# A change to a kernel

A Trainium2 kernel in Tile. Each change is traced through the code before it is run; then its result is given, and at the end why.

## The inputs

From the reference program:

~~~python
D_MODEL = 1024
BATCH = 1
SEQ = 256
DEPTH = 2
MLA_HEADS = 4
QK_NOPE_DIM = 128
QK_ROPE_DIM = 64
QK_HEAD_DIM = QK_NOPE_DIM + QK_ROPE_DIM
V_HEAD_DIM = 128
Q_LORA_RANK = 256
KV_LORA_RANK = 128
ROPE_THETA = 10000.0
SB_HEADS = 4
SB_HEAD_DIM = 128
D_FF = 2816
CONV_WIDTH = 3
BLOCK_Q = 128
SUB = 16
N_SUB = BLOCK_Q // SUB
EPS = 1e-6
N_MOD = 6
MLA_WIDTH = MLA_HEADS * V_HEAD_DIM
SB_WIDTH = SB_HEADS * SB_HEAD_DIM
IN_SPLITS = (Q_LORA_RANK, KV_LORA_RANK, QK_ROPE_DIM, SB_WIDTH, SB_WIDTH, SB_WIDTH, D_MODEL, D_MODEL)
D_IN = sum(IN_SPLITS)
IN_SPLIT_POINTS = [sum(IN_SPLITS[:i + 1]) for i in range(len(IN_SPLITS) - 1)]
GRID_W = 64
CTX_LEN = 256
HEAD_DIM = 64
N_HEADS_A = 8
N_KV_A = 2
N_HEADS_B = 8
N_KV_B = 2
BRANCH_WIDTH = 512
CONV_K = 3
WINDOW = 128
Q_BLOCK = 128
N_BRANCH = 3
N_EXPERTS = 16
EXPERT_HIDDEN = 1024
CAPACITY_FACTOR = 2
ROPE_BASE = 10000.0
NEG_INF = -1e30
KV_A = N_KV_A * HEAD_DIM
KV_B = N_KV_B * HEAD_DIM
KV_END = 2 * KV_A + 2 * KV_B
def setup_inputs(seed=0):
    out = dict(first_inputs(seed))
    for name, value in second_inputs(seed + 1).items():
        if name != "x":
            out[name + "_2"] = value
    return out
def setup_inputs(seed=0):
    import zlib
    import numpy as np
    out = dict(_drawn_inputs(seed))
    spreads = {}
    factors = {'g_norm1': 7.918,
     'b_in': 6.365,
     'g_q_lat': 8.0,
     'g_kv_lat': 8.0,
     'g_q_head': 8.0,
     'g_k_head': 8.0,
     'g_norm2': 5.15,
     'b_conv': 5.183,
     'ctx_2': 2.939,
     'g_mix_2': 5.053,
     'g_ffn_2': 17.013,
     'qg_a_2': 38.721,
     'kg_a_2': 37.868,
     'qg_b_2': 50.464,
     'kg_b_2': 58.255,
     'sink_b_2': 8.0}
    for name, (base, spread) in spreads.items():
        noise = np.random.default_rng([zlib.crc32(name.encode()), seed]).standard_normal(out[name].shape)
        drawn = base * np.exp(spread * noise) if base else spread * noise
        out[name] = __import__('jax').numpy.asarray(drawn.astype(out[name].dtype))
    for name, factor in factors.items():
        out[name] = (out[name] * factor).astype(out[name].dtype)
    return out
~~~

## The kernel

This version passes the check below. Parts that the changes do not touch are left out, as marked.

~~~python
import math
from contextlib import ExitStack
import numpy as np
import concourse.bass as bass
import concourse.tile as tile
from concourse import mybir
F32 = mybir.dt.float32
F32R = mybir.dt.float32r
I32 = mybir.dt.int32
AF = mybir.ActivationFunctionType
OP = mybir.AluOpType
AX = mybir.AxisListType
PSUM = bass.MemoryType.PSUM
P = 128
S = 256
D = 1024
KT = D // P
DEPTH = 2
DFF = 2816
EPS = 1e-6
NEG = -1e30
N_EXP = 16
CAP = 32
GE = 4
NW = 5
N8 = 6
GAP = 1
K4E = 2
DIRECT = [2, 0, 6, 6]
N4 = 5
NH = 3
HALVES = {"k4": ("k4", "k4"), "whl": ("wh", "wl")}
BUFS = {"k4": N4, "wh": NH, "wl": 3}
CONST_WIDTHS = [
# ... lines 35 to 39 left out
CONST_SIZE = [sum(w for _, w in g) for g in CONST_WIDTHS]
CONST_START = [sum(CONST_SIZE[:i]) for i in range(4)]
NCONST = CONST_SIZE[0] + max(CONST_SIZE[1:3])
CONST_AT = {}
# ... lines 44 to 48 left out
NFIRST = 2 * P + 5
# ... lines 50 to 88 left out
    def __init__(self, kernel, x, bank=None, proj=None):
        self.kernel, self.x, self.ps, self.bank, self.proj = kernel, x, None, bank or kernel.ad, proj
# ... lines 91 to 105 left out
    def end(self, tag):
        kn = self.kernel
        return kn.rsqrt(self.ps, S, 1.0 / D, out=kn.t([P, S], tag, 1))
class Kernel:
    def __init__(self, tc, ctx, io, out, consts):
        self.tc, self.nc, self.io, self.out = tc, tc.nc, io, out
        self.n = 0
        self.one = ctx.enter_context(tc.tile_pool(name="one", bufs=1))
        self.sb = ctx.enter_context(tc.tile_pool(name="sb", bufs=1))
        self.ps = ctx.enter_context(tc.tile_pool(name="ps", bufs=1, space=PSUM))
        self.cst = self.one.tile([P, NCONST], F32, name="cst")
        self.nc.sync.dma_start(self.cst[:, :NFIRST], consts[:, :NFIRST])
        self.consts = consts
        self.rt = self.one.tile([P, 2, S], F32, name="rope")
        self.fill = []
        self.wsel = 0
        self.table, self.head, self.users, self.before = None, None, [], []
        self.hook, self.last_mm = None, None
        self.ada_tags, self.ada_tag = [], "w"
    def const_rest(self):
        n = CONST_SIZE[0] + CONST_SIZE[1]
        self.nc.sync.dma_start(self.cst[:, NFIRST:n], self.consts[:, NFIRST:n])
    def const_second(self):
        a, n = CONST_START[2], CONST_SIZE[2]
        self.nc.sync.dma_start(self.cst[:, CONST_SIZE[0]:CONST_SIZE[0] + n], self.consts[:, a:a + n])
        a, n = CONST_START[3], CONST_SIZE[3]
        self.nc.sync.dma_start(self.rt, self.consts[:, a:a + n].rearrange("p (a b) -> p a b", a=2))
    def c(self, name):
        a, w = CONST_AT[name]
        return self.cst[:, a:a + w]
    def t(self, shape, tag, bufs, dt=F32):
        self.n += 1
        return self.sb.tile(list(shape), dt, name=f"{tag}_{self.n}", tag=tag, bufs=bufs)
    def k8(self, shape, dt=F32):
        return self.t(shape, "k8", N8, dt)
    def k4(self, shape, dt=F32):
        return self.t(shape, "k4", N4, dt)
    def k2(self, shape, dt=F32):
        return self.t(shape, "k2", 4, dt)
    def k1(self, shape, dt=F32):
        return self.t(shape, "k1", 10, dt)
    def tiny(self, shape, dt=F32):
        return self.t(shape, "tiny", 16, dt)
    def wh(self, shape, dt=F32R):
        return self.t(shape, "wh", NH, dt)
    def wl(self, shape, dt=F32R):
        return self.t(shape, "wl", 3, dt)
    def mm(self, shape=(P, 512)):
        self.n += 1
        return self.ps.tile(list(shape), F32, name=f"mm_{self.n}", tag="mm", bufs=2)
    def dd(self, shape=(P, S)):
        self.n += 1
        return self.ps.tile(list(shape), F32, name=f"dd_{self.n}", tag="dd", bufs=3)
    def acc(self, shape=(P, 512)):
        self.n += 1
        return self.ps.tile(list(shape), F32, name=f"acc_{self.n}", tag="acc", bufs=3)
    def filler(self, n):
        for _ in range(n):
            if not self.fill:
                return
            self.fill.pop(0)()
    def drain(self):
        self.filler(len(self.fill))
    def wtile(self, shape, tag):
        return self.t(shape, tag, {"w": NW, "k8": N8, "pt": 2}.get(tag, 1))
    def wload(self, src, k0, nk, c0, nc_, tag="w"):
        t = self.wtile([P, nk, nc_], tag)
        self.nc.sync.dma_start(t, src[k0 * P:(k0 + nk) * P, c0:c0 + nc_].rearrange("(k p) n -> p k n", p=P))
        return t
    def wload_pairs(self, src, k0, nk, c0, nc_):
        t = self.t([P, nk, nc_], "w", NW)
        for f in range(2):
            r = f * 256 + k0 * 64
            self.nc.sync.dma_start(t[f * 64:(f + 1) * 64],
                                   src[r:r + nk * 64, c0:c0 + nc_].rearrange("(k p) n -> p k n", p=64))
        return t
    def split(self, src, h, l):
        self.nc.scalar.copy(h, src)
        self.nc.vector.tensor_tensor(l, src, h.bitcast(F32), op=OP.subtract)
    def wsplit(self, shape, parts):
        h, l = self.wh(shape), self.wl(shape)
        for src, put in parts:
            self.split(src, put(h), put(l))
        return h, l
    def wsplit1(self, src, shape):
        return self.wsplit(shape, [(src, lambda t: t)])
    def mm3(self, ps, w, x, first=True, last=True, group=False):
        ops = []
        for k in range(len(w)):
            (wh, wl), (xh, xl) = w[k], x[k]
            ops += [(wh, xh), (wh, xl), (wl, xh)]
        for i, (a, b) in enumerate(ops):
            self.last_mm = self.nc.tensor.matmul(ps, a, b, start=first and i == 0, stop=last and i == len(ops) - 1,
                                  skip_group_check=group)
    def fm(self, ps, w, x, **kw):
        wh, wl = w
        xh, xl = x
        kn = wh.shape[1]
        self.mm3(ps, [(wh[:, k], wl[:, k]) for k in range(kn)], [(xh[:, k], xl[:, k]) for k in range(kn)], **kw)
    def use_table(self, table):
        if table == self.table:
            return
        old, self.table, self.users, self.head = self.users, table, [], None
        if table == "ln_exp":
            self.head = self.nc.scalar.preload_act_table_set("natural_log_exp_and_others")
            for i in old:
                self.order(i, self.head)
        else:
            self.before = old
    def act(self, out, in_, func, **kw):
        table = {AF.Ln: "ln_exp", AF.Exp: "ln_exp", AF.Tanh: "tanh", AF.Silu: "silu", AF.Sin: "sin"}.get(func)
        if table:
            self.use_table(table)
        i = self.nc.scalar.activation(out, in_, func, **kw)
        if table:
            if self.head is None:
                self.head = i
                for j in self.before:
                    self.order(j, i)
            else:
                self.order(self.head, i)
            self.users.append(i)
        return i
    def order(self, a, b):
        a, b = (getattr(i, "ins", i) for i in (a, b))
        self.tc.add_manual_dep(b, a.name, mybir.DependencyInfo(mybir.DependencyClass.NoSync, mybir.DependencyReason.DATA),
                               reason="table order")
    def fm2(self, jobs, x):
        xh, xl = x
        for k in range(KT):
            for ps, w in jobs:
                self.mm3(ps, [(w[0][:, k], w[1][:, k])], [(xh[:, k], xl[:, k])], first=k == 0, last=k == KT - 1)
    def rsqrt(self, ps, n, scale, shape=None, out=None):
        nc = self.nc
        big = n > 256
# ... lines 241 to 248 left out
        self.act(f(y), ps, AF.Ln, bias=self.c("eps"), scale=scale)
        nc.vector.tensor_scalar(f(v), ps, scale, EPS, op0=OP.mult, op1=OP.add)
        self.act(y, y, AF.Exp, scale=-0.5)
# ... lines 252 to 256 left out
    def to_fm(self, src_dram, dst):
        nc = self.nc
        tm = self.k8([P, 2, D])
        nc.sync.dma_start(tm, src_dram.rearrange("(t p) d -> p t d", p=P))
        for t in range(2):
            for g in range(2):
                ps = self.mm((P, 4, P))
                for i in range(4):
                    k = 4 * g + i
                    nc.tensor.transpose(ps[:, i], tm[:, t, k * P:(k + 1) * P], self.c("ident"))
                nc.vector.tensor_copy(dst[:, 4 * g:4 * g + 4, t * P:(t + 1) * P], ps)
    def rows_in(self, pieces):
        r = self.t([P, P], "rows", 1)
        for row, col, src, rows, cols in pieces:
            self.nc.sync.dma_start(r[row:row + rows, col:col + cols], src.rearrange("(r c) -> r c", c=cols))
        return r
    def rows_out(self, r, n, o):
        ps = self.mm((P, P))
        self.nc.tensor.transpose(ps[:, :n], r[:n], self.c("ident")[:n, :n])
        self.nc.vector.tensor_copy(o, ps[:, :n])
        return o
    def rows_to_cols(self, n, pieces, name):
        return self.rows_out(self.rows_in(pieces), n, self.t([P, n], name, 2))
    def silu_cols(self, names, o):
        io = self.io
        r = self.rows_in([(8 * i, 0, io[n] if n == "c_ctx_2" else io[n][0], 8, P) for i, n in enumerate(names)])
        n = 8 * len(names)
        self.act(r[:n], r[:n], AF.Silu)
        return self.rows_out(r, n, o)
    def setup(self):
        self.cc1 = self.silu_cols(["c"], self.one.tile([P, 1, KT], F32, name="cc1").rearrange("p a b -> p (a b)"))[:, None, :]
        self.cs1 = self.k1([P, KT, 32])
        self.nc.vector.tensor_copy(self.cs1, self.cc1[:, 0, :, None].to_broadcast([P, KT, 32]))
        self.cs2 = self.one.tile([P, KT, 32], F32, name="cs2")
        self.x = self.one.tile([P, KT, S], F32, name="x_res")
    def setup2(self):
        t = self.cc2 = self.one.tile([P, 2, KT], F32, name="cc2")
        self.silu_cols(["c_2", "c_ctx_2"], t.rearrange("p a b -> p (a b)"))
        for s in range(2):
            self.nc.vector.tensor_copy(self.cs2[:, :, 16 * s:16 * s + 16], t[:, s, :, None].to_broadcast([P, KT, 16]))
    def rope_tables(self):
# ... lines 298 to 316 left out
        self.act(cos, b, AF.Sin, bias=self.c("halfpi"), scale=-1.0)
    def ada(self, w, cc, cs, bias, ns, direct):
        mod = self.t([P, ns, 48], "mod", 2)
        state = {}
        def bias_add(ps, c0, nj):
            for s in range(ns):
                i = bias[0][:, c0:c0 + nj]
                o = mod[:, s, c0:c0 + nj]
                if len(ps[s].shape) == 3:
                    o, i = (a.rearrange("p (g j) -> p j g", j=4) for a in (o, i))
                self.nc.vector.tensor_tensor(o, ps[s], i, op=OP.add)
# ... lines 328 to 365 left out
            def go():
                nc = self.nc
                t = self.wload(w, 2 * c, 2, 1024 * b, 1024, tag=self.ada_tag)
                if c == 0:
                    state[b] = [self.k4([P, 1024]) for _ in range(ns)]
                for j in range(2):
                    for s, a in enumerate(state[b]):
                        f = cc[:, s, 2 * c + j:2 * c + j + 1]
                        if c == 0 and j == 0:
                            nc.vector.tensor_scalar(a, t[:, j], f, None, op0=OP.mult)
                        else:
                            nc.vector.scalar_tensor_tensor(a, t[:, j], f, a, op0=OP.mult, op1=OP.add)
# ... lines 378 to 386 left out
    def ad(self):
        self.n += 1
        return self.ps.tile([P, 512], F32, name=f"ad_{self.n}", tag="mm", bufs=2)
    def stats(self, x, tag):
        st = Stats(self, x)
        for k in range(KT):
            st.add(k)
        return st.end(tag)
    def norm(self, x, a, b, r):
        for k in range(KT):
            h = self.k1([P, S])
            self.nc.vector.scalar_tensor_tensor(h, x[:, k], a[:, k:k + 1], r, op0=OP.mult, op1=OP.mult)
            yield k, h, b[:, k:k + 1]
    def norm_hl(self, x, a, b, r, tags=("hh", "hl")):
        nc = self.nc
        hh, hl = (self.t([P, KT, S], n, 2 if n == "pt" else 1, F32R) for n in tags)
        for k, h, bk in self.norm(x, a, b, r):
            self.act(hh[:, k], h, AF.Identity, bias=bk)
            nc.vector.scalar_tensor_tensor(hl[:, k], h, bk, hh[:, k].bitcast(F32), op0=OP.add, op1=OP.subtract)
        return hh, hl
    def scale_cols(self, g, sc):
        a = self.tiny([P, KT])
        self.nc.vector.scalar_tensor_tensor(a, sc, 1.0, g, op0=OP.add, op1=OP.mult)
        return a
    def half(self, src, n):
        a = self.tiny([P, n])
        self.nc.vector.tensor_scalar(a, src, 0.5, None, op0=OP.mult)
        return a
# ... lines 415 to 434 left out
    def first_layer(self, l, cols, mod, then, r):
# ... lines 436 to 440 left out
        hh, hl = h = self.norm_hl(x, self.scale_cols(c1[:, 48:56], m[:, 8:16]), m[:, 0:8], r)
        bias = lambda i: c1[:, 64 + i:65 + i]
        gates_b = self.half(c1[:, 80:96], 16)
        def proj(w, j):
            ps = self.dd()
            self.fm(ps, self.wsplit1(w[:, :, j * P:(j + 1) * P], [P, KT, P]), h)
            return ps
# ... lines 448 to 450 left out
        jobs = [(self.dd(), self.wsplit1(w[:, :, j * P:(j + 1) * P], [P, KT, P])) for j in range(2)]
# ... lines 452 to 465 left out
        ps = proj(w, 0)
        kl, sq = self.k1([P, S]), self.k1([P, S])
        self.act(kl, ps, AF.Identity, bias=bias(2))
        self.act(sq, ps, AF.Square, bias=bias(2))
# ... lines 470 to 477 left out
        ps = self.dd()
        self.fm(ps, wk, h)
        kr, krsq = self.k1([P, S]), self.k1([P, S])
        self.act(kr, ps, AF.Identity, bias=bias(3))
        self.act(krsq, ps, AF.Square, bias=bias(3))
# ... lines 483 to 486 left out
        def heads(dst, b0, c0):
            for cc in range(2):
                w = self.wload(w_in, 0, KT, c0 + 256 * cc, 256)
                for j in range(2):
                    ps = proj(w, j)
                    i = 2 * cc + j
                    self.act(dst[:, i], ps, AF.Identity, bias=bias(b0 + i))
                self.filler(1)
# ... lines 495 to 586 left out
        for g in range(2):
            wb = [self.wload(io[n][l], 0, 4, 512 * g, 512) for n in ("w_branch_mla", "w_branch_sb")]
            for j in range(4):
                i = 4 * g + j
                tt = []
                for b, y in ((0, ym), (1, ysb)):
                    ws = self.wsplit1(wb[b][:, :, j * P:(j + 1) * P], [P, 4, P])
                    ps = self.dd()
                    self.fm(ps, ws, (y[:, 0], y[:, 1]))
                    u = self.k1([P, S])
                    nc.vector.scalar_tensor_tensor(u, gt[b][:, i], 1.0, ps, op0=OP.add, op1=OP.mult)
                    tt.append(u)
                nc.vector.tensor_tensor(tt[0], tt[0], tt[1], op=OP.add)
                self.split(tt[0], mh[:, i], ml[:, i])
            self.filler(1)
        g1 = self.half(m[:, 16:24], KT)
# ... lines 603 to 608 left out
        return self.ffn(l, h, c2, c3, m[:, 40:48])
    def tokens(self, ps, w, hh, hl):
        for f in range(2):
            ws = self.wsplit1(w[:, 4 * f:4 * f + 4], [P, 4, w.shape[2]])
            for t in range(2):
                a = slice(t * P, (t + 1) * P)
                self.mm3(ps[t], [(hh[:, 4 * f + k, a], hl[:, 4 * f + k, a]) for k in range(4)],
                         [(ws[0][:, k], ws[1][:, k]) for k in range(4)], first=f == 0, last=f == 1)
    def out_proj(self, w_out, merged, gate, x, st, side=None):
        for g in range(4):
            w = self.wload(w_out, 0, KT, 256 * g, 256)
            for j in range(2):
                i = 2 * g + j
                ps = self.dd()
                self.fm(ps, self.wsplit1(w[:, :, j * P:(j + 1) * P], [P, KT, P]), merged)
                self.nc.vector.scalar_tensor_tensor(x[:, i], ps, gate[:, i:i + 1], x[:, i], op0=OP.mult, op1=OP.add)
                st.add(i)
                if side:
                    for _ in range(2 if i < 7 else 100):
                        next(side, None)
    def rope(self, q, n, cos, sin):
        nc = self.nc
        if n is None:
            ps = self.mm((P, S))
            o, u = self.k1([P, S]), self.k1([P, S])
            nc.tensor.matmul(ps, self.c("rot"), q, start=True, stop=True)
        else:
            ps = self.mm((P, n, S))
            o, u = self.k2([P, n, S]), self.k2([P, n, S])
            nc.tensor.matmul(ps, self.c("rot"), q, start=True, stop=True)
            cos, sin = (a[:, None, :].to_broadcast([P, n, S]) for a in (cos, sin))
        nc.vector.tensor_tensor(o, q, cos, op=OP.mult)
        nc.vector.tensor_tensor(u, ps, sin, op=OP.mult)
        nc.vector.tensor_tensor(o, o, u, op=OP.add)
        return o
    def mla_attention(self, hd, qn, qr, kn, krp, v, y):
        nc = self.nc
        sc = 192.0 ** -0.5
        ps = self.acc()
        for i, (o, n) in enumerate(((0, P), (P, S))):
            a = slice(i * P, (i + 1) * P)
            dst = ps[:, o:o + n]
# ... lines 651 to 655 left out
        mx, sm = self.tiny([P, 2]), self.tiny([P, 2])
        e = self.k2([P, 384])
        for i, (o, n) in enumerate(((0, P), (P, S))):
            nc.vector.reduce_max(mx[:, i:i + 1], ps[:, o:o + n], axis=AX.X)
        nc.vector.tensor_scalar(mx, mx, -sc, None, op0=OP.mult)
        for i, (o, n) in enumerate(((0, P), (P, S))):
            self.act(e[:, o:o + n], ps[:, o:o + n], AF.Exp, bias=mx[:, i:i + 1], scale=sc,
                                 accum_out=sm[:, i:i + 1])
        nc.vector.reciprocal(sm, sm)
        for i, (o, n) in enumerate(((0, P), (P, S))):
            nc.vector.tensor_scalar(e[:, o:o + n], e[:, o:o + n], sm[:, i:i + 1], None, op0=OP.mult)
        pt = self.mm()
        for i in range(3):
            nc.tensor.transpose(pt[:, i * P:(i + 1) * P], e[:, (0, 1, 2)[i] * P:(i + 1) * P], self.c("ident"))
        et = self.k2([P, 384])
        nc.scalar.copy(et, pt[:, :384])
        po = self.mm((P, S))
        b = slice(hd * P, (hd + 1) * P)
        nc.tensor.matmul(po, v[:, 0, b], et[:, 0:S], start=True, stop=False)
        nc.tensor.matmul(po[:, P:S], v[:, 1, b], et[:, S:384], start=False, stop=True)
        self.split(po, y[:, 0, hd], y[:, 1, hd])
    def sb_attention(self, hd, q, k, v, y):
        nc = self.nc
        sc = 128.0 ** -0.5
        diag = lambda t: t.rearrange("p (a b) -> p a b", b=P)[:, 0:3:2]
        both = lambda n: self.c(n)[:, None, :].to_broadcast([P, 2, P])
        ps = self.acc()
        nc.tensor.matmul(ps[:, 0:S], k[:, hd, 0:P], q[:, hd], start=True, stop=True, skip_group_check=True)
        nc.tensor.matmul(ps[:, S:384], k[:, hd, P:S], q[:, hd, P:S], start=True, stop=True, skip_group_check=True)
        z, e, sp = (self.k2([P, 384]) for _ in range(3))
        self.act(z, ps[:, :384], AF.Copy, scale=sc)
        self.act(e, ps[:, :384], AF.Abs, scale=sc)
        self.act(e, e, AF.Exp, scale=-1.0)
        self.act(e, e, AF.Ln, bias=self.c("one"))
        nc.vector.scalar_tensor_tensor(sp, z, 0.0, e, op0=OP.max, op1=OP.add)
        nc.vector.tensor_tensor(diag(sp), diag(sp), both("keep"), op=OP.mult)
# ... lines 692 to 701 left out
        nc.tensor.matmul(po[:, P:S], v[:, 1, b], z[:, S:384], start=False, stop=True)
        self.split(po, y[:, 0, hd], y[:, 1, hd])
    def ffn(self, l, h, c2, c3, gate):
        nc, io = self.nc, self.io
        up, down = io["w_up"][l], io["w_down"][l]
        NT = DFF // P
        accs = [self.acc((P, 2, S)) for _ in range(3)] + [self.mm((P, 2, S))]
        late = []
        def conv(ps, i):
            o = self.k1([P, S])
            self.act(o, ps, AF.Identity, bias=c3[:, 44 + i:45 + i], scale=c3[:, i:i + 1])
            for tap, d in ((1, 1), (0, 2)):
                nc.vector.scalar_tensor_tensor(o[:, d:], ps[:, :S - d], c2[:, 44 * tap + i:44 * tap + i + 1], o[:, d:],
                                               op0=OP.mult, op1=OP.add)
            return o
        def lower(i, w, j, g):
            def go():
                ws = self.wsplit1(w[:, j].rearrange("p (m n) -> p m n", m=KT), [P, KT, P])
                for mi in range(KT):
                    self.mm3(accs[mi // 2][:, mi % 2], [(ws[0][:, mi], ws[1][:, mi])], [g],
                             first=i == 0 and mi % 2 == 0, last=i == NT - 1, group=True)
            return go
        self.ada_tag = "k8"
        for ch in range(NT // 2):
            wa = self.wload(up, 0, KT, 256 * ch, 256)
            wv = self.wload(up, 0, KT, DFF + 256 * ch, 256)
            wd = self.wload(down, 2 * ch, 2, 0, D)
            for j in range(2):
                i = 2 * ch + j
                jobs = [(self.dd(), self.wsplit1(w[:, :, j * P:(j + 1) * P], [P, KT, P])) for w in (wa, wv)]
                if i == 0:
                    self.fm2(jobs, h)
                else:
                    self.fm(*jobs[0], h)
                a = conv(jobs[0][0], i)
                self.act(a, a, AF.Silu)
                if self.hook:
                    self.hook()
                    self.hook = None
                if i:
                    self.fm(*jobs[1], h)
                v = conv(jobs[1][0], NT + i)
                nc.vector.tensor_tensor(a, a, v, op=OP.mult)
                g = self.k1([P, S], F32R), self.k1([P, S], F32R)
                self.split(a, *g)
                late.append(lower(i, wd, j, g))
                if len(late) > 2:
                    late.pop(0)()
                self.filler(1 + j)
        self.ada_tag = "w"
        [f() for f in late]
        st = Stats(self, self.x)
        for mi in range(KT):
# ... lines 755 to 758 left out
    def cols2(self, l):
        io = self.io
        v = lambda n: io[n + "_2"][l]
        pieces = [(0, 0, v("b_ada"), 48, P), (48, 0, v("g_mix"), 8, P), (56, 0, v("g_ffn"), 8, P)]
        for r, n in enumerate(("qg_a", "kg_a", "qg_b", "kg_b")):
            pieces += [(64 + r, 64 * f, v(n), 1, 64) for f in range(2)]
        pieces.append((68, 0, v("conv_w").rearrange("a b -> (a b)"), 12, P))
        c = self.rows_to_cols(80, pieces, "c1")
        sink = self.t([P, 8], "sink", 2)
        self.nc.sync.dma_start(sink, io["sink_b_2"][l:l + 1].to_broadcast([P, 8]))
        nsink = self.t([P, 8], "nsink", 2)
        self.nc.vector.tensor_scalar(nsink, sink, -1.0, None, op0=OP.mult)
        return c, sink, nsink
    def head_norm(self, ps, g, rot, gain):
        nc = self.nc
        sq, q = self.k1([P, S]), self.k1([P, S])
        self.act(sq, ps, AF.Square)
        nc.vector.tensor_scalar(q, ps, g, gain, op0=OP.mult, op1=OP.mult)
        pr = self.mm((P, S))
        nc.tensor.matmul(pr, self.c("bd64"), sq, start=True, stop=True)
        r = self.rsqrt(pr, S, 1.0 / 64)
        if rot:
            q = self.rope(q, None, self.rt[:, 0], self.rt[:, 1])
        return q, r
    def kv(self, l, s, h, c, kk, vv):
        nc = self.nc
        w_in = self.io["w_in_2"][l]
        ws = [self.wload(w_in, 0, KT, 256 * br, 256) for br in range(2)]
        jobs = [(self.dd(), self.wsplit1(w[:, :, 0:P], [P, KT, P])) for w in ws]
        self.fm2(jobs, h)
        for br, w in enumerate(ws):
            q, r = self.head_norm(jobs[br][0], c[:, 65 + 2 * br:66 + 2 * br], s == 0, 1.0)
            nc.vector.tensor_tensor(kk[:, br, S * s:S * s + S], q, r, op=OP.mult)
        pv = [self.dd() for _ in range(2)]
        for f in range(2):
            hv = self.wsplit([P, 4, S], [(w[:, 4 * f:4 * f + 4, P:S], lambda t, br=br: t[:, :, P * br:P * br + P])
                                         for br, w in enumerate(ws)])
            for t in range(2):
                a = slice(t * P, (t + 1) * P)
                self.mm3(pv[t], [(h[0][:, 4 * f + k, a], h[1][:, 4 * f + k, a]) for k in range(4)],
                         [(hv[0][:, k], hv[1][:, k]) for k in range(4)], first=f == 0, last=f == 1)
        for t in range(2):
            nc.scalar.copy(vv[:, 2 * s + t], pv[t])
    def attend(self, br, s, q, kk, vv, sinks, o):
        nc = self.nc
# ... lines 804 to 806 left out
        for mt in range(4):
            pt = self.t([P, 2, len(kts), S], "pt", 2)
            for qb in range(2):
                scores = []
                mask = br == 1 and s == 0
                for f in range(2):
                    ps = self.acc()
                    a = slice(64 * f, 64 * f + 64)
                    nc.tensor.matmul(ps[:, :n], q[a, mt, qb * P:(qb + 1) * P], kk[a, br, lo:512],
                                     start=True, stop=not mask, skip_group_check=True)
                    scores.append(ps)
                for f, ps in enumerate(scores):
                    hd = 4 * f + mt
                    if mask:
# ... lines 821 to 825 left out
                    if br == 1:
                        es = self.tiny([P, 1])
                        nc.vector.tensor_tensor(mx, mx, nsink[:, hd:hd + 1], op=OP.min)
                        self.act(es, mx, AF.Exp, bias=sink[:, hd:hd + 1])
                    e = self.k2([P, n])
                    self.act(e, ps[:, :n], AF.Exp, bias=mx, accum_out=sm)
                    if br == 1:
                        nc.vector.tensor_tensor(sm, sm, es, op=OP.add)
                    nc.vector.reciprocal(sm, sm)
                    nc.vector.tensor_scalar(e, e, sm, None, op0=OP.mult)
                    pp = self.mm((P, len(kts), P))
                    for i in range(len(kts)):
                        nc.tensor.transpose(pp[:, i], e[:, i * P:(i + 1) * P], self.c("ident"))
                    dst = pt[:, f, :, qb * P:(qb + 1) * P]
                    nc.scalar.copy(dst, pp)
            po = self.mm((P, S))
            for i, kt in enumerate(kts):
                for f in range(2):
                    nc.tensor.matmul(po[64 * f:64 * f + 64], vv[:, kt, P * br + 64 * f:P * br + 64 * f + 64], pt[:, f, i],
                                     start=i == 0, stop=i == len(kts) - 1, skip_group_check=True)
            self.split(po, o[:, 0, mt], o[:, 1, mt])
    def mix_norm(self, s, x, mod, cols, r, tags=("hh", "hl")):
        m = mod[:, s]
        return self.norm_hl(x, self.scale_cols(cols[0][:, 48:56], m[:, 8:16]), m[:, 0:8], r, tags)
    def route_in(self, l, s, mod, cols):
        wr = self.t([P, KT, N_EXP], "wr", 2)
        self.nc.sync.dma_start(wr, self.io["w_router_2"][l].rearrange("(k p) e -> p k e", p=P))
        m = mod[:, s]
        return wr, self.scale_cols(cols[0][:, 56:64], m[:, 32:40]), m[:, 24:32]
    def mixer(self, l, s, x, mod, cols, kk, vv, h, side=None):
# ... lines 856 to 861 left out
        for br in range(2):
            half = [self.wload(w_in, 4 * f, 4, 512 + 512 * br, 512) for f in range(2)]
            q = self.k4([P, 4, S])
            for mt in range(4):
                parts = []
                for f in range(2):
                    src = half[f].rearrange("p k (f h d) -> p k f h d", f=2, h=4)[:, :, :, mt, :]
                    parts.append((src, lambda t, f=f: t[:, 4 * f:4 * f + 4].rearrange("p k (f d) -> p k f d", f=2)))
                ps = self.dd()
                self.fm(ps, self.wsplit([P, KT, P], parts), h)
                qq, r = self.head_norm(ps, c[:, 64 + 2 * br:65 + 2 * br], s == 0, 0.125)
                nc.vector.tensor_tensor(q[:, mt], qq, r, op=OP.mult)
                self.filler(1)
            outs[br] = self.k8([P, 2, 4, S], F32R)
            self.attend(br, s, q, kk, vv, (sink, nsink), outs[br])
        def proj(c0, done):
            for cc in range(2):
                w = self.wload(w_in, 0, KT, c0 + 256 * cc, 256)
                for j in range(2):
                    ps = self.dd()
                    self.fm(ps, self.wsplit1(w[:, :, j * P:(j + 1) * P], [P, KT, P]), h)
                    done(2 * cc + j, ps)
                self.filler(1)
        u, cv = self.k4([P, 4, S]), self.k4([P, 4, S])
        outs[2] = self.k8([P, 2, 4, S], F32R)
        def conv_c(j, ps):
            nc.scalar.copy(u[:, j], ps)
        def conv_x(j, ps):
            nc.vector.tensor_tensor(u[:, j], u[:, j], ps, op=OP.mult)
            tap = lambda i: c[:, 68 + 4 * i + j:69 + 4 * i + j]
            self.act(cv[:, j], u[:, j], AF.Copy, scale=tap(1))
            nc.vector.scalar_tensor_tensor(cv[:, j, 1:], u[:, j, :S - 1], tap(0), cv[:, j, 1:], op0=OP.mult, op1=OP.add)
            nc.vector.scalar_tensor_tensor(cv[:, j, :S - 1], u[:, j, 1:], tap(2), cv[:, j, :S - 1],
                                           op0=OP.mult, op1=OP.add)
        def conv_b(j, ps):
            nc.vector.tensor_tensor(cv[:, j], cv[:, j], ps, op=OP.mult)
            self.split(cv[:, j], outs[2][:, 0, j], outs[2][:, 1, j])
        proj(2048, conv_c)
        proj(2560, conv_x)
        proj(1536, conv_b)
        merged = self.k8([P, KT, S])
        mhl = [self.t([P, KT, S], "pt", 2, F32R) for _ in range(2)]
        for n, br in enumerate((2, 0, 1)):
            for g in range(4):
                w = self.wload(w_in, 0, KT, 3072 + D * br + 256 * g, 256)
                if g % 2 == 0:
                    wo = (self.wload if br == 2 else self.wload_pairs)(wb[br], 0, 4, 256 * g, 512)
                gates = []
                for j in range(2):
                    ps = self.dd()
                    self.fm(ps, self.wsplit1(w[:, :, j * P:(j + 1) * P], [P, KT, P]), h)
                    t = self.k1([P, S])
                    self.act(t, ps, AF.Tanh, scale=0.5)
                    gates.append(t)
                for j in range(2):
                    i = 2 * g + j
# ... lines 918 to 925 left out
                    if n == 2:
                        self.split(merged[:, i], mhl[0][:, i], mhl[1][:, i])
                self.filler(1)
        wr, a, b = route
# ... lines 930 to 938 left out
    def router(self, s, st, cc, tag):
        nc = self.nc
        e = slice(32 * s, 32 * s + N_EXP)
        ident = self.c("ident")
        r = st.end(tag)
        lt = self.k1([P, S])
        nc.vector.tensor_tensor(lt[e], st.pl[e], r[e], op=OP.mult)
        ps = self.mm((P, 2, N_EXP))
        for t in range(2):
            nc.tensor.matmul(ps[:, t], lt[e, t * P:(t + 1) * P], ident[e, e], start=True, stop=False)
            nc.tensor.matmul(ps[:, t], cc[e].to_broadcast([N_EXP, P]), ident[e, e], start=False, stop=True)
        mx, wide_aff = self.tiny([P, 2]), self.k1([P, 2, e.stop])
        if s:
            nc.gpsimd.memset(wide_aff, 0.0)
        aff = wide_aff[:, :, e]
        wide = lambda a: a[:, :, None].to_broadcast([P, 2, N_EXP])
        nc.vector.tensor_reduce(mx, ps, axis=AX.X, op=OP.max)
        nc.vector.tensor_tensor(aff, ps, wide(mx), op=OP.subtract)
        self.act(aff, aff, AF.Exp)
        nc.vector.tensor_reduce(mx, aff, axis=AX.X, op=OP.add)
        nc.vector.reciprocal(mx, mx)
        nc.vector.tensor_tensor(aff, aff, wide(mx), op=OP.mult)
        ps = self.mm((P, S))
        for t in range(2):
            nc.tensor.transpose(ps[:e.stop, t * P:(t + 1) * P], wide_aff[:, t], ident)
        at, sl = self.sa[e, S:2 * S], self.sa[e, 0:S]
        nc.vector.tensor_copy(at, ps[e])
        wk, m8 = self.k1([P, S])[e], self.k1([P, 32])[e]
        cur = at
        for i in range(4):
            nc.vector.max(m8[:, 8 * i:8 * i + 8], cur)
            if i < 3:
                nc.vector.match_replace(wk, m8[:, 8 * i:8 * i + 8], cur, -1.0)
                cur = wk
        thr = m8[:, 31:32]
        cat, num = (self.k2([P, 2 * S])[e] for _ in range(2))
        nc.vector.tensor_scalar(cat[:, :S], at, thr, None, op0=OP.is_gt)
        nc.vector.tensor_scalar(cat[:, S:], at, thr, None, op0=OP.is_equal)
        ones = self.c("ones")[e, 0:1].to_broadcast([N_EXP, 2 * S])
        nc.vector.tensor_tensor_scan(num, ones, cat, 0.0, op0=OP.mult, op1=OP.add)
        nc.vector.tensor_tensor(num, num, cat, op=OP.mult)
        nc.vector.tensor_tensor(sl, num[:, :S], num[:, S:], op=OP.add)
        return r
    def token_major(self):
        th, tl = (self.t([P, 2, D], n, 1, F32R) for n in ("hh", "hl"))
        ps = []
        def put(k, h):
            if k % 4 == 0:
                ps[:] = [self.acc((P, 4, P)) for _ in range(2)]
            for t in range(2):
                self.nc.tensor.transpose(ps[t][:, k % 4], h[:, t * P:(t + 1) * P], self.c("ident"))
                if k % 4 == 3:
                    a = slice(128 * (k - 3), 128 * (k + 1))
                    self.split(ps[t].rearrange("p a b -> p (a b)"), th[:, t, a], tl[:, t, a])
        return th, tl, put
    def again(self, x, a, b, r, put):
        for k, h0, bk in self.norm(x, a, b, r):
            h = self.k1([P, S])
            self.act(h, h0, AF.Identity, bias=bk)
            put(k, h)
            yield
    def gather(self, s, th, tl, xs):
        nc = self.nc
        e = slice(32 * s, 32 * s + N_EXP)
        ps = self.mm((P, 2, N_EXP))
        for t in range(2):
            nc.tensor.transpose(ps[:, t], self.sa[e, t * P:(t + 1) * P], self.c("ident")[e, e])
        st = self.k1([P, 2, N_EXP])
        nc.vector.tensor_copy(st, ps)
        hot = [self.k2([P, N_EXP, CAP], F32R) for _ in range(2)]
        for t in range(2):
            nc.vector.tensor_tensor(hot[t], self.c("iota")[:, None, :].to_broadcast([P, N_EXP, CAP]),
                                    st[:, t, :, None].to_broadcast([P, N_EXP, CAP]), op=OP.is_equal)
        yield
        for k in range(KT):
            ps = self.mm()
            a = slice(k * P, (k + 1) * P)
            for t in range(2):
                b = hot[t].rearrange("p e c -> p (e c)")
                nc.tensor.matmul(ps, th[:, t, a], b, start=t == 0, stop=False)
                nc.tensor.matmul(ps, tl[:, t, a], b, start=False, stop=t == 1)
            nc.scalar.copy(xs[k // 4][:, k % 4], ps)
            yield
    def gate_map(self, s):
        nc = self.nc
        e = slice(32 * s, 32 * s + N_EXP)
        g = self.k4([P, 4, S])
        for i in range(4):
            ps = self.mm()
            nc.tensor.matmul(ps, self.c("rep")[e, i * P:(i + 1) * P], self.sa[e], start=True, stop=True)
            u = self.k1([P, S])
            nc.scalar.copy(u, ps[:, S:])
            nc.vector.scalar_tensor_tensor(g[:, i], ps[:, :S], self.c("slot"), u, op0=OP.is_equal, op1=OP.mult)
        return g
    def expert_loads(self, l, early, ring):
        ws = [self.io[n][l] for n in ("w_e_gate_2", "w_e_up_2", "w_e_down_2")]
        todo = [(ws[which][GE * gi + e], kp, which == 2 and gi == N_EXP // GE - 1) for gi in range(N_EXP // GE)
                for which in range(3) for kp in range(4) for e in range(GE)]
        tags = early + [ring[i % len(ring)] for i in range(len(todo) - len(early))]
        self.loaded = []
        def more(n):
            for _ in range(min(n, len(todo))):
                w, kp, cols = todo.pop(0)
                tag = tags.pop(0)
                if tag in HALVES:
                    t = []
                    for k, n in enumerate(HALVES[tag]):
                        u = self.t([P, 1024], n, BUFS[n])
                        if cols:
                            u = u.rearrange("p (k n) -> p k n", k=4)
                            src = w[512 * k:512 * k + 512, 256 * kp:256 * kp + 256].rearrange("(k p) n -> p k n", p=P)
                            t += [u[:, i] for i in range(4)]
                        else:
                            src = w[(2 * kp + k) * P:(2 * kp + k + 1) * P]
                            t.append(u)
                        self.nc.sync.dma_start(u, src)
                elif cols:
                    u = self.wload(w, 0, KT, 256 * kp, 256, tag=tag)
                    t = [u[:, k] for k in range(KT)]
                else:
                    u = self.wload(w, 2 * kp, 2, 0, 1024, tag=tag)
                    t = [u[:, k] for k in range(2)]
                self.loaded.append(t)
        self.more = more
        more(len(early))
    def experts(self, l, groups, gather, done):
        nc, io = self.nc, self.io
        ns = len(groups)
        def product(which, gi, lhs):
            accs = [[self.acc(), self.acc()], [self.acc(), self.mm()]] if ns == 2 else [[self.acc(), self.acc()]]
            for kp in range(4):
                if gather and which == 0 and gi == 0:
                    for _ in range(3 if kp == 0 else 2):
                        next(gather)
                self.more(max(0, GE - len(self.loaded)))
                tiles = [self.loaded.pop(0) for _ in range(GE)]
                for s in range(ns):
                    for k in range(2):
                        for n in range(2):
                            for e in range(GE):
                                nc.tensor.matmul(accs[s][n][32 * e:32 * e + 32], lhs(s, 2 * kp + k, e),
                                                 tiles[e][k][:, 512 * n:512 * n + 512],
                                                 start=kp == 0 and k == 0, stop=kp == 3 and k == 1,
                                                 skip_group_check=True)
            return accs
        for gi in range(N_EXP // GE):
            pick = lambda s, k, e: groups[s][2][k // 4][:, k % 4, (GE * gi + e) * CAP:(GE * gi + e + 1) * CAP]
            acts, actt = [], []
            pa = product(0, gi, pick)
            for s in range(ns):
                a = self.wh([P, D], F32)
                for n in range(2):
                    self.act(a[:, 512 * n:512 * n + 512], pa[s][n], AF.Silu)
                acts.append(a)
            pu = product(1, gi, pick)
            if gi == 0:
                maps = [self.gate_map(g[3]) for g in groups]
            for s in range(ns):
                tt = self.wl([P, KT, P], F32)
                for n in range(2):
                    a = acts[s][:, 512 * n:512 * n + 512]
                    nc.vector.tensor_tensor(a, a, pu[s][n], op=OP.mult)
                    ps = self.dd((P, 4, P))
                    for i in range(4):
                        nc.tensor.transpose(ps[:, i], a[:, i * P:(i + 1) * P], self.c("ident"))
                    nc.scalar.copy(tt[:, 4 * n:4 * n + 4], ps)
                actt.append(tt)
            down = lambda s, k, e: actt[s][:, k, 32 * e:32 * e + 32]
            def scatter(s, k, y):
                x, gate, _, _ = groups[s]
                ps = self.dd()
                nc.tensor.matmul(ps, y[:, k * P:(k + 1) * P], maps[s][:, gi], start=True, stop=True)
                nc.vector.scalar_tensor_tensor(x[:, k], ps, gate[:, k:k + 1], x[:, k], op0=OP.mult, op1=OP.add)
            ys = [self.k4([P, D]) for _ in range(ns)]
            if gi < N_EXP // GE - 1:
                py = product(2, gi, down)
                for s in range(ns):
                    for n in range(2):
                        nc.scalar.copy(ys[s][:, 512 * n:512 * n + 512], py[s][n])
                    for k in range(KT):
                        scatter(s, k, ys[s])
                continue
            for q in range(4):
                self.more(max(0, GE - len(self.loaded)))
                tiles = [self.loaded.pop(0) for _ in range(GE)]
                for s in range(ns):
                    ps = self.acc((P, S))
                    for k in range(KT):
                        for e in range(GE):
                            nc.tensor.matmul(ps[32 * e:32 * e + 32], down(s, k, e), tiles[e][k], start=k == 0,
                                             stop=k == KT - 1, skip_group_check=True)
                    nc.scalar.copy(ys[s][:, 256 * q:256 * q + 256], ps)
                    for k in range(2 * q, 2 * q + 2):
                        scatter(s, k, ys[s])
                        done(s, k)
    def second(self, n2, prep, rx, rc):
        self.const_second()
        self.sa = self.one.tile([P, 2 * S], F32, name="sa")
        for l in range(n2):
            last = l == n2 - 1
            mod, cols = prep(l)
            kk = self.k4([P, 2, 512])
            vv = self.k4([P, 4, S])
            groups, side = [], None
            if last:
                hc = self.mix_norm(1, self.xc, mod, cols, rc, ("pt", "pt"))
                h = self.mix_norm(0, self.x, mod, cols, rx)
                self.kv(l, 1, hc, cols[0], kk, vv)
                self.kv(l, 0, h, cols[0], kk, vv)
            else:
                h = self.mix_norm(1, self.xc, mod, cols, rc)
                self.kv(l, 1, h, cols[0], kk, vv)
                st = self.mixer(l, 1, self.xc, mod, cols, kk, vv, h)
                h = self.mix_norm(0, self.x, mod, cols, rx)
                self.kv(l, 0, h, cols[0], kk, vv)
                rc = self.router(1, *st, "rr")
                a, b = self.scale_cols(cols[0][:, 56:64], mod[:, 1, 32:40]), mod[:, 1, 24:32]
                xsc = []
                def side(a=a, b=b, rc=rc, xsc=xsc):
                    th, tl, put = self.token_major()
                    yield from self.again(self.xc, a, b, rc, put)
                    xsc.extend(self.k8([P, 4, N_EXP * CAP]) for _ in range(2))
                    yield from self.gather(1, th, tl, xsc)
                groups.append((self.xc, mod[:, 1, 40:48], xsc, 1))
            st = self.mixer(l, 0, self.x, mod, cols, kk, vv, h, side)
            if last:
                early, ring = ["w"] * 5 + ["k8"] * 6 + ["k4"] * K4E + ["whl"] * 3, "w k8 w k8 hh w k8 k4 w k8 hl k8 w k4 k8".split()
            else:
                early, ring = ["w"] * 5 + ["k8"] * 3 + ["k4"] + ["whl"] * 3, "w k8 w hh w k8 hl w k8 w k4".split()
            self.expert_loads(l, early, ring)
            r = self.router(0, *st, "rx")
            a, b = self.scale_cols(cols[0][:, 56:64], mod[:, 0, 32:40]), mod[:, 0, 24:32]
            th, tl, put = self.token_major()
            for _ in self.again(self.x, a, b, r, put):
                pass
            xs = [self.t([P, 4, N_EXP * CAP], "pt", 2) for _ in range(2)]
            groups.append((self.x, mod[:, 0, 40:48], xs, 0))
            sts = [Stats(self, g[0], b) for g, b in zip(groups, (self.ad, self.mm))]
            tm = []
            def done(s, k):
                if not last:
                    sts[s].add(k)
                    return
                if k % 2 == 0:
                    tm[:] = [self.dd((P, 2, 2, P))]
                for t in range(2):
                    self.nc.tensor.transpose(tm[0][:, t, k % 2], self.x[:, k, t * P:(t + 1) * P], self.c("ident"))
                if k % 2:
                    o = self.k2([P, 2, S])
                    self.nc.vector.tensor_copy(o, tm[0].rearrange("p t k n -> p t (k n)"))
                    self.nc.scalar.dma_start(self.out[:, (k - 1) * P:(k + 1) * P].rearrange("(t p) n -> p t n", p=P), o)
            self.experts(l, groups, self.gather(0, th, tl, xs), done)
            if not last:
                rc, rx = sts[0].end("rr"), sts[1].end("rx")
    def store(self):
        nc = self.nc
        for t in range(2):
            tm = self.k4([P, D])
            for g in range(2):
                ps = self.mm((P, 4, P))
                for i in range(4):
                    k = 4 * g + i
                    nc.tensor.transpose(ps[:, i], self.x[:, k, t * P:(t + 1) * P], self.c("ident"))
                nc.vector.tensor_copy(tm[:, 512 * g:512 * g + 512], ps.rearrange("p a b -> p (a b)"))
            nc.sync.dma_start(self.out[t * P:(t + 1) * P], tm)
def body(tc, io, out, consts, n1=DEPTH, n2=DEPTH):
    with ExitStack() as ctx:
        k = Kernel(tc, ctx, io, out, consts)
        k.setup()
        if n1 < 2:
            k.setup2()
        plans = [(1, l) for l in range(n1)] + [(2, l) for l in range(n2)]
        done = {}
        def prep(i):
            if i in done or i >= len(plans):
                return
            ns, l = plans[i]
# ... lines 1216 to 1219 left out
            if ns == 1:
                g = k.cols1(l)
                box.append(next(g)[:, 0:48])
                if i == 0:
                    k.ada_tags = ["w"] * NW + ["k8"] * (KT - NW)
                    k.filler(KT)
                    k.const_rest()
                cols = next(g)
            else:
                cols = k.cols2(l)
                box.append(cols[0][:, 0:48])
            done[i] = mod, cols
        def begin(i):
            prep(i)
            k.drain()
            prep(i + 1)
            return done[i]
        def load_ctx():
            k.xc = k.k8([P, KT, S])
            k.to_fm(io["ctx_2"][0], k.xc)
            rc.append(k.stats(k.xc, "rr"))
        rc = []
        k.rope_tables()
# ... lines 1243 to 1247 left out
        for l in range(n1):
            if l:
                begin(l)
            if l == 0 and n1 > 1:
                k.hook = k.setup2
            def then(l=l):
                if l == 0:
                    prep(1)
                if l == n1 - 1 and n2:
                    load_ctx()
            r = k.first_layer(l, done[l][1], done[l][0], then, r)
# ... lines 1259 to 1264 left out
_INS = ["x", "c", "positions", "w_ada", "b_ada", "g_norm1", "w_in", "b_in", "g_q_lat", "w_uq", "g_kv_lat", "w_ukv",
# ... lines 1266 to 1268 left out
def kernel(**inputs):
# ... lines 1270 to 1273 left out
    def give(name, a):
        arrays[f"in_{name}_dram"] = a
        return nc.dram_tensor(f"in_{name}_dram", a.shape, mybir.dt.from_np(a.dtype), kind="ExternalInput").ap()
# ... lines 1277 to 1279 left out
    out = nc.dram_tensor("out_0_dram", (S, D), F32, kind="ExternalOutput").ap()
# ... lines 1281 to 1285 left out
~~~

## The check

Each version is built for the chip and then run in the instruction-level simulator with its race detector on. The run must end, and the outputs must be finite and agree with the reference within bounds. A version can fail by a data race, a semaphore race, a deadlock, NaN or inf, wrong values, a read of memory that it has not written, or a refusal by the build. The simulator fills memory that was never written with NaN and refuses most reads of bytes that still belong to an earlier tile. Tile gives a tile its slot at its first write; tiles of one tag take their slots in the order in which the code first writes them, while other ready work may be reordered; a deadlock over slots is found when the kernel is built.

## Change 1, to the kernel above

~~~diff
--- before.py
+++ after.py
@@ -989,12 +989,17 @@
                 self.nc.tensor.transpose(ps[t][:, k % 4], h[:, t * P:(t + 1) * P], self.c("ident"))
                 if k % 4 == 3:
                     a = slice(128 * (k - 3), 128 * (k + 1))
-                    self.split(ps[t].rearrange("p a b -> p (a b)"), th[:, t, a], tl[:, t, a])
+                    src = ps[t].rearrange("p a b -> p (a b)")
+                    h, l = th[:, t, a], tl[:, t, a]
+                    self.nc.scalar.copy(h, src)
+                    self.nc.scalar.copy(l.bitcast(F32), src)
+                    self.nc.gpsimd.tensor_tensor(l, l.bitcast(F32), h.bitcast(F32), op=OP.subtract)
         return th, tl, put
     def again(self, x, a, b, r, put):
-        for k, h0, bk in self.norm(x, a, b, r):
-            h = self.k1([P, S])
-            self.act(h, h0, AF.Identity, bias=bk)
+        for k in range(KT):
+            u, h = self.k1([P, S]), self.k1([P, S])
+            self.nc.gpsimd.tensor_tensor(u, x[:, k], r, op=OP.mult)
+            self.act(h, u, AF.Identity, bias=b[:, k:k + 1], scale=a[:, k:k + 1])
             put(k, h)
             yield
     def gather(self, s, th, tl, xs):
~~~

### Trace

1. The diff has two hunks.
 - `token_major.put`: the `self.split(...)` call becomes `src = ps[t].rearrange(...)`, `h, l = th[:, t, a], tl[:, t, a]`, two ScalarE copies and one GpSimd subtract. It touches the `acc` PSUM tiles (bufs=3) and the `hh`/`hl` tiles `[P, 2, D]`, F32R, bufs=1. It binds the names `h` and `l` inside `put(k, h)`.
 - `again`: the loop over `self.norm(...)` becomes a direct loop. Two `k1` tiles `u`, `h` are taken per trip, GpSimd multiplies `x[:, k]` by `r`, and ScalarE applies `scale=a[:, k:k + 1]` and `bias=b[:, k:k + 1]`. It touches tag `k1` (bufs=10).

2. `again`, arithmetic. Formerly `norm` gave `h = (x * a) * r` and `again` then added `bk`. The new form gives `u = x * r` and then `func(scale * in + bias)`, which the Trainium skill (ScalarE: Activation LUTs) states for ACTIVATE, with scale and bias allowed as `[128,1]` pointers. The result is `x*r*a + b`, equal up to rounding. This closes on that formula.

3. `again`, slots. Each trip used to take one `k1` inside `norm` and one in `again`. It now takes `u` and `h`, again two, first written in the order u then h. For k=0, 3 and 7 the count is 2, 8 and 16 tiles taken from the ring, as before. No slot pressure is added. `norm` stays in use through `norm_hl`.

4. `again`, engine legality. `x[:, k]` belongs to `x_res` or the `k8` tile of `xc`, both SBUF. `r` comes from `kn.rsqrt(..., out=kn.t([P, S], tag, 1))`, an SBUF tile. `u` is SBUF. GpSimd therefore meets no PSUM operand here. The GpSimd write and ScalarE read of `u` are on tracked tiles, so Tile supplies the wait.

5. `put`, the new split. `src` is PSUM and is read only by ScalarE; the subtract's inputs are `l` and `h`, slices of `tl` and `th` in SBUF. GpSimd never reads PSUM. The subtract writes `l` in place over its own input at the same addresses, elementwise, with core k on its own 16 partitions, so no core reads another core's partitions. Numerically `l = src - round(src)`, the same as `split`. The two ScalarE copies and the subtract are ordered through `th` and `tl`, which Tile tracks.

6. `put`, the `acc` banks. `acc((P, 4, P))` is 4*128*4 = 2048 bytes, one bank. Two are taken at k=0 and two at k=4, from three slots. The readers of each tile are now two ScalarE copies in place of one ScalarE and one VectorE instruction. The release still follows the last reader, so there is no cycle.

7. The name `h`. Is the parameter still the input tile at each transpose? Trip k=0: `ps[:]` is filled; for t=0 and t=1 the transpose reads `h[:, 0:128]` and `h[:, 128:256]` of the F32 `k1` tile. `k % 4 == 3` is false, so nothing rebinds `h`. Trips 1 and 2 are alike.

8. Trip k=3, t=0: the transpose reads `h[:, 0:128]` of the `k1` tile into `ps[0][:, 3]`, which is right. The branch is then taken: `a = slice(0, 512)` and `h, l = th[:, 0, a], tl[:, 0, a]`. `put` has one local name `h`, so the parameter is lost and `h` is now a `[128, 512]` F32R slice of `th`.

9. Trip k=3, t=1: the loop body begins with `self.nc.tensor.transpose(ps[t][:, k % 4], h[:, t * P:(t + 1) * P], self.c("ident"))`. Its input is now `th[:, 0, 128:256]`, dtype F32R, not the `k1` tile. The output `ps[1][:, 3]` is F32, because `acc` makes F32 tiles, and the identity is a slice of `cst`, F32. The shape fits: 128 by 128 in, 128 by 128 out.

10. Is the read of `th[:, 0, 128:256]` of written bytes? The ScalarE copy for t=0 wrote `th[:, 0, 0:512]` before it in program order, and Tile tracks it. There is therefore neither an unwritten read nor a race.

11. Are those operands consistent in dtype? The transpose has an F32R data operand beside an F32 identity, with an F32 output. The Trainium skill (PSUM) states that transposes write the input dtype uncast, so a transpose's output is to be of its input's dtype; here the input is F32R and the output F32. In the printed code every matmul pairs F32R with F32R (`mm3`, `gather`) or F32 with F32, every printed transpose has F32 input, identity and output, and each F32R tile is bitcast to F32 when another engine reads it. This transpose mixes the two on both counts, at a place the author did not intend. A builder that compares a transpose's output and input dtypes, or the two matmul operand dtypes, stops at this line while tracing. The Trainium skill does not say outright that the F32R and F32 pair is refused.

12. If the build let it through, what would the values be? `ps[1][:, 3]` would hold the transpose of `th[:, 0, 128:256]`, namely feature block 1 of tokens 0-127 turned back to features by tokens, in place of block 3 of tokens 128-255. Then `th[:, 1, 384:512]` and `tl[:, 1, 384:512]` are wrong. Trip k=7 repeats this with `a = slice(512, 1024)`: `th[:, 0, 640:768]` lands in columns 896-1023 for t=1. Two of eight feature blocks of half the tokens would reach the experts wrong, in both layers and both streams; finite but far off.

13. Remaining places. The caller in `again` passes `h` by value of the name, so its own variable is unharmed. `th` and `tl` keep shape `[P, 2, D]` for `gather`. `l` is written first as F32 through a bitcast and last as F32R by GpSimd, which is what the F32R matmul in `gather` reads.

14. Weighing: the rebinding of `h` at k=3, t=0 is certain on every schedule, since it is Python scoping. It produces an F32R transpose into an F32 PSUM tile with an F32 identity, met when the kernel is built, before any value can be compared. The forecast is a refusal by the build at that transpose; the second possibility, if the mixed dtypes are accepted, is wrong values from the same line.

Verdict before the run: the build refuses it (chance of passing: 2 in 100).

### Result

The version was refused by the build.

~~~text
AssertionError: matmul: lhsT has dtype dt.float32r and rhs dt.float32; when either input is float32 or float32r both must have the same dtype (the compiler back end fails NEFF generation with NCC_IBIR034 "Mixing of 32-bit and non-32-bit Matmult inputs not supported"); tensor_copy one operand into a tile of the other's dtype
  line 628, in out_proj: next(side, None)
  line 1164, in side: yield from self.again(self.xc, a, b, rc, put)
  line 1003, in again: put(k, h)
  line 989, in put: self.nc.tensor.transpose(ps[t][:, k % 4], h[:, t * P:(t + 1) * P], self.c("ident"))
~~~

## Trying a fix

Steps 8, 9 and 11 found this fault: line 989's transpose passes the rebound `h` as the float32r lhsT against the float32 `ident` as rhs. The repair must leave parameter `h` bound to its `k1` tile for t=1, so the split's two slices need other names.

~~~diff
--- before.py
+++ after.py
@@ -991,8 +991,8 @@
                     a = slice(128 * (k - 3), 128 * (k + 1))
                     src = ps[t].rearrange("p a b -> p (a b)")
-                    h, l = th[:, t, a], tl[:, t, a]
-                    self.nc.scalar.copy(h, src)
-                    self.nc.scalar.copy(l.bitcast(F32), src)
-                    self.nc.gpsimd.tensor_tensor(l, l.bitcast(F32), h.bitcast(F32), op=OP.subtract)
+                    hi, lo = th[:, t, a], tl[:, t, a]
+                    self.nc.scalar.copy(hi, src)
+                    self.nc.scalar.copy(lo.bitcast(F32), src)
+                    self.nc.gpsimd.tensor_tensor(lo, lo.bitcast(F32), hi.bitcast(F32), op=OP.subtract)
         return th, tl, put
     def again(self, x, a, b, r, put):
~~~

With `hi` and `lo`, both transposes of every trip read the F32 `k1` tile beside the F32 `ident`, so dtypes and values are right. No tile or slot is added. The remaining risk is a fault hidden so far: `lo` is written as F32 through a bitcast before GpSimd rewrites it as F32R for `gather`, and a check on F32R producers might object to that first write. The last write is F32R, so a pass is likely. Chance of passing: 83 in 100.

The patched version was refused by the build.

~~~text
DOES NOT COMPILE: [INTERNAL_ERROR] [NCC_INLA001] Unhandled exception with message: === BIR verification failed ===
Reason: Instruction output is consumed by FP32r matmult I-17120 but is not rounded to FP32r
Instruction: I-16963
Opcode: TensorCopy
Instruction Source: (TensorCopy: I-16963)Source Kernel "kernel:"File "kernel.py",line 995
Output index: 0
Argument AP:
Access Pattern: [[2048,128],[1,512]]
Offset: 0
Memory Location: {hl_3026_16902}@SB<0,149312>(128x8192)#Internal DebugInfo: <hl_3026_16902||[128, 2, 1024]>
[cut]
~~~

### A second try, on top of the first

The first fault is gone; another that it hid now shows. The message names a copy into `hl`, 512 columns wide, at line 995: `self.nc.scalar.copy(lo.bitcast(F32), src)`. `token_major` makes `tl` from tag `hl` as F32R, and `gather` feeds it to F32R matmuls. The verifier counts this F32 write as a producer of those operands, although the GpSimd subtract rewrites the bytes later. The change set it off by staging unrounded PSUM data in `lo`. Copying into `lo` as F32R would satisfy the rule but round away the very remainder. GpSimd cannot read PSUM, so the staging copy needs its own F32 SBUF tile. Tag `k2` already holds 512 F32 columns, and no printed `k2` tile stays live across `put`. The message is cut.

~~~diff
--- before.py
+++ after.py
@@ -993,6 +993,7 @@
                     hi, lo = th[:, t, a], tl[:, t, a]
                     self.nc.scalar.copy(hi, src)
-                    self.nc.scalar.copy(lo.bitcast(F32), src)
-                    self.nc.gpsimd.tensor_tensor(lo, lo.bitcast(F32), hi.bitcast(F32), op=OP.subtract)
+                    full = self.k2([P, 512])
+                    self.nc.scalar.copy(full, src)
+                    self.nc.gpsimd.tensor_tensor(lo, full, hi.bitcast(F32), op=OP.subtract)
         return th, tl, put
     def again(self, x, a, b, r, put):
~~~

`hi` and `lo` are now each written only as F32R, `lo` by the GpSimd subtract, and `full` never reaches a matmul. `k2` keeps its four slots of 2048 bytes per partition. Four more tiles are taken per call of `again`, each freed by its subtract, before `gather` takes the two `hot` tiles, so no cycle over slots appears. The remaining doubt is whether the verifier accepts a GpSimd output as rounded; VectorE's is accepted in `split`. Chance of passing: 85 in 100.

The patched version passed the check.

The run confirms that both refusals are gone and that a GpSimd subtract is accepted as the F32R producer of `lo`; the patched version was not run on a chip. The two renamed slices and the F32 tile `full` cure both faults, and both GpSimd moves of the change stay. Given up is staging in place: each split now takes a `k2` slot. The printed code shows no other place to mend.

## Why change 1 failed

Two rules decide the case, and both come from the messages. If either matmul input is float32 or float32r, both must have the same dtype; a transpose is held to that too. A copy or subtract on an engine that writes an operand of an F32R matmul must round it to F32R, and a later rounded write over the same bytes does not excuse an earlier unrounded one.

Before the change `self.split(...)` kept both rules. It received the slices as arguments, so nothing in `put` was rebound. Its VectorE subtract read the unrounded values straight from PSUM, so each half was written once, as F32R. GpSimd has no PSUM access, so moving the subtract there requires an unrounded copy in SBUF, in a tile that no F32R matmul reads.

On a chip. The build refuses this version, so no program exists and nothing reaches a chip.

The trace in hindsight. The forecast was right. Steps 8 and 9 decided it: the rebinding at k=3, t=0, met by the transpose at t=1. Step 11 left two candidate checks open, output against input dtype and the two operands; the first message settles it for the operand pair.

Step 13 saw the F32 write through a bitcast and passed over it, looking only at the last write; the first try's run refused that earlier write.

Step 12 is false in "in both layers and both streams": `token_major` runs for `self.x` in both layers but for `self.xc` only through the generator `side`, which is defined when `not last`, so three times in all with DEPTH 2. Its wrong values were not run; the patched version lacks that fault.

Step 4's claim that `r` is the SBUF tile rests on left-out lines of `rsqrt`.

Step 1 is false in "The diff has two hunks": the printed diff has one hunk, which changes two places.

To carry over. When a helper call is inlined into a loop body, check whether a new local name equals a parameter or other local that later code, a later trip of the same loop included, still reads. Follow the rebound name's dtype into any matmul or transpose, where this builder refuses float32 or float32r beside any other dtype. Then check every write to a tile that an F32R matmul reads, not only the last: keep unrounded staging data in a tile of its own.
